# A change to a kernel

A Trainium2 kernel in raw Bass. Each change is traced through the code before it is run; then its result is given, and at the end why.

## The inputs

From the reference program:

~~~python
D_MODEL = 1024
BATCH = 1
SEQ = 128
DEPTH = 1
DEC_BATCH = 1
DEC_SEQ = 2048
PAST_LEN = 128
GRID_W = 64
MIX_W = D_MODEL
ATT_W = MIX_W // 2
RET_W = MIX_W - ATT_W
HEAD_DIM = 64
N_Q_HEADS = ATT_W // HEAD_DIM
N_KV_HEADS = 2
Q_PER_KV = N_Q_HEADS // N_KV_HEADS
KV_W = N_KV_HEADS * HEAD_DIM
N_RET_HEADS = 4
RET_DV = RET_W // N_RET_HEADS
RET_DK = RET_DV // 2
RET_QK_W = N_RET_HEADS * RET_DK
ROPE_THETA = 10000.0
Q_BLOCK = 128
RET_CHUNK = 128
N_EXPERTS = 16
EXPERT_FF = 1024
CAPACITY_FACTOR = 2
EPS = 1e-6
IN_COLS = ATT_W + 2 * KV_W + 2 * RET_QK_W + 2 * RET_W
SPLIT_POINTS = (ATT_W, ATT_W + KV_W, ATT_W + 2 * KV_W, ATT_W + 2 * KV_W + RET_QK_W,
                ATT_W + 2 * KV_W + 2 * RET_QK_W, ATT_W + 2 * KV_W + 2 * RET_QK_W + RET_W)
kernel_name = 'hymba_dit_retention_ec_step'
_drawn_inputs = setup_inputs
def setup_inputs(seed: int = 0) -> dict:
    key = jax.random.key(seed)
    ks = jax.random.split(key, 24)
    f32 = jnp.float32
    def nrm(k, shape, scale):
        return jax.random.normal(k, shape, f32) * scale
    base_decay = np.log(-np.log(1.0 - 2.0 ** (-5.0 - np.arange(N_RET_HEADS)))).astype(np.float32)
    return {
        'x_prompt': nrm(ks[0], (BATCH, SEQ, D_MODEL), 1.0),
        'x_sample': nrm(ks[1], (DEC_BATCH, DEC_SEQ, D_MODEL), 1.0),
        'cache_attn_k': nrm(ks[2], (DEC_BATCH, DEPTH, PAST_LEN, N_KV_HEADS, HEAD_DIM), 1.0),
        'cache_attn_v': nrm(ks[3], (DEC_BATCH, DEPTH, PAST_LEN, N_KV_HEADS, HEAD_DIM), 1.0),
        'state_ret': nrm(ks[4], (DEC_BATCH, DEPTH, 2, N_RET_HEADS, RET_DK, RET_DV), 0.5),
        'c': nrm(ks[5], (DEC_BATCH, D_MODEL), 1.0),
        'c_ctx': nrm(ks[6], (D_MODEL,), 1.0),
        'w_mod': nrm(ks[7], (DEPTH, D_MODEL, 6 * D_MODEL), D_MODEL ** -0.5),
        'b_mod': nrm(ks[8], (DEPTH, 6 * D_MODEL), 0.02),
        'norm1_w': 1.0 + nrm(ks[9], (DEPTH, D_MODEL), 0.02),
        'norm2_w': 1.0 + nrm(ks[10], (DEPTH, D_MODEL), 0.02),
        'w_in': nrm(ks[11], (DEPTH, D_MODEL, IN_COLS), D_MODEL ** -0.5),
        'q_norm_w': 1.0 + nrm(ks[12], (DEPTH, HEAD_DIM), 0.02),
        'k_norm_w': 1.0 + nrm(ks[13], (DEPTH, HEAD_DIM), 0.02),
        'ret_decay_logit': jnp.asarray(base_decay)[None, None, :] + nrm(ks[14], (DEPTH, 2, N_RET_HEADS), 0.1),
        'ret_gn_w': 1.0 + nrm(ks[15], (DEPTH, N_RET_HEADS, RET_DV), 0.02),
        'w_out': nrm(ks[16], (DEPTH, MIX_W, D_MODEL), MIX_W ** -0.5),
        'w_router': nrm(ks[17], (DEPTH, D_MODEL, N_EXPERTS), D_MODEL ** -0.5),
        'w_gate': nrm(ks[18], (DEPTH, N_EXPERTS, D_MODEL, EXPERT_FF), D_MODEL ** -0.5),
        'w_up': nrm(ks[19], (DEPTH, N_EXPERTS, D_MODEL, EXPERT_FF), D_MODEL ** -0.5),
        'w_down': nrm(ks[20], (DEPTH, N_EXPERTS, EXPERT_FF, D_MODEL), EXPERT_FF ** -0.5),
        'norm_f_w': 1.0 + nrm(ks[21], (D_MODEL,), 0.02),
    }
def setup_inputs(seed=0):
    import zlib
    import numpy as np
    out = dict(_drawn_inputs(seed))
    spreads = {}
    factors = {'cache_attn_k': 4.216,
     'cache_attn_v': 4.998,
     'state_ret': 3.215,
     'q_norm_w': 5.374,
     'k_norm_w': 8.168,
     'ret_gn_w': 12.875,
     'norm_f_w': 7.618,
     'norm2_w': 4.208}
    for name, (base, spread) in spreads.items():
        noise = np.random.default_rng([zlib.crc32(name.encode()), seed]).standard_normal(out[name].shape)
        drawn = base * np.exp(spread * noise) if base else spread * noise
        out[name] = __import__('jax').numpy.asarray(drawn.astype(out[name].dtype))
    for name, factor in factors.items():
        out[name] = (out[name] * factor).astype(out[name].dtype)
    return out
~~~

## The kernel

This version passes the check below. Parts that the changes do not touch are left out, as marked.

~~~python
from contextlib import ExitStack
import concourse.bass as bass
from concourse import mybir
P = 128
D = 1024
DC = D // P
T_LAT = 2048
NT = T_LAT // P
T_CTX = 128
NTA = NT + 1
GRID_W = 64
HD = 64
NQ = 8
NKV = 2
QPK = NQ // NKV
NH = NQ + NKV
ATT_W = NQ * HD
KV_W = NKV * HD
RH = 4
DK = 64
DV = 128
RQK = RH * DK
RET_W = RH * DV
IN_COLS = ATT_W + 2 * KV_W + 2 * RQK + 2 * RET_W
QK_W = ATT_W + KV_W
REST_W = IN_COLS - QK_W
NE = 16
FF = 1024
FC = FF // P
CAP = 2 * T_LAT // NE
CAP_CTX = 2 * T_CTX // NE
SLOTS = CAP + CAP_CTX
EPS = 1e-6
# ... lines 34 to 37 left out
I32 = mybir.dt.int32
# ... lines 39 to 48 left out
class Core:
    def __init__(self, nc, ctx):
        self.nc, self.ctx = nc, ctx
        self.own = []
    def sb(self, name, shape, dt=F32):
        return self.ctx.enter_context(self.nc.sbuf_tensor(name, shape, dt))
    def ps(self, name, shape, dt=F32):
        return self.ctx.enter_context(self.nc.psum_tensor(name, shape, dt))
    def sem(self, name):
        self.own.append(self.ctx.enter_context(self.nc.semaphore(name)))
        return self.own[-1]
    def clear(self):
        with self.nc.Block() as block:
            @block.sync
            def _(sp):
                for sem in self.own:
                    self.nc.sync.sem_clear(sem)
    def sems(self, name, n):
        return [self.sem(f"{name}_{i}") for i in range(n)]
# ... lines 68 to 71 left out
def conditioning_and_projection_weights(nc, g, w_hi, w_lo, a):
    with ExitStack() as ctx:
# ... lines 74 to 76 left out
        NB = 4
        rows = k.sb("m_rows", [NV, P])
# ... lines 79 to 81 left out
        raw = [k.sb(f"m_raw{i}", [P, IN_COLS]) for i in range(2)]
# ... lines 83 to 91 left out
        block = blocks.enter_context(nc.Block())
        @block.sync
        def _(sp):
            for n, (v, at) in enumerate([(a["b_mod"][0], 0), (a["norm1_w"][0], NORM1), (a["norm2_w"][0], NORM2),
                                         (a["c"][0], COND), (a["c_ctx"], COND + DC)]):
                m = v.shape[0] // P
                sp.dma_start(rows[at:at + m, :], v.rearrange("(k p) -> k p", p=P)).then_inc(rows_in, 16)
            for b in range(NB):
                sp.dma_start(wm[b][:, :, :], wmod_v[0, b]).then_inc(wm_in[b], 16)
            with sp.Fori(1, NG // NB) as q:
                for b in range(NB):
                    sp.wait_ge(wm_used[b], q)
                    sp.dma_start(wm[b][:, :, :], wmod_v[bass.ds(q, 1), b].rearrange("a p k n -> (a p) k n"))\
                      .then_inc(wm_in[b], 16)
        @block.gpsimd
        def _(pool):
            nc.gpsimd.memset(g["ident"][:, :], 0.0).then_inc(ident_in, 1)
            pool.wait_ge(ident_in, 1)
            nc.gpsimd.affine_select(out=g["ident"][:, :], in_=g["ident"][:, :], compare_op=ALU.not_equal, fill=1.0,
                                    base=0, pattern=[[-1, P]], channel_multiplier=1).then_inc(ident_ok, 1)
        @block.tensor
        def _(pe):
            pe.wait_ge(rows_in, 80)
            pe.wait_ge(ident_ok, 1)
            nc.tensor.transpose(ps_cols[:, :], rows[:, :], g["ident"][0:NV, 0:NV]).then_inc(cols_t, 1)
            pe.wait_ge(c_ok, 1)
            for q in range(NG // NB):
                for b in range(NB):
                    pe.wait_ge(wm_in[b], 16 * (q + 1))
                    for h in range(GC // P):
                        e = (q * NB + b) * (GC // P) + h
                        for c in range(DC):
                            mm = nc.tensor.matmul(ps_mod[:, e, :], wm[b][:, c, h * P:(h + 1) * P], cc[:, c, :],
                                                  start=(c == 0), stop=(c == DC - 1))
                    mm.then_inc(wm_used[b], 1)
        @block.scalar
        def _(act):
            def load(c):
                act.dma_start(raw[c % 2][:, :], a["w_in"][0, c * P:(c + 1) * P, :]).then_inc(raw_in[c % 2], 16)
            load(0)
            load(1)
            act.wait_ge(cols_ok, 1)
            nc.scalar.activation(ce[:, :, :], cols[:, COND:COND + 2 * DC].rearrange("p (s k) -> p k s", s=2), ACT.Exp, scale=-1.0)\
                .then_inc(ce_ok, 1)
            for c in range(DC):
                act.wait_ge(raw_in[c % 2], 16 * (c // 2 + 1))
                nc.scalar.activation(w_hi[:, c, :], raw[c % 2][:, :], ACT.Copy).then_inc(hi_ok, 1)
                if c + 2 < DC:
                    act.wait_ge(lo_ok, c + 1)
                    load(c + 2)
        @block.vector
        def _(dve):
            dve.wait_ge(cols_t, 1)
            nc.vector.tensor_copy(cols[:, :], ps_cols[:, :]).then_inc(cols_ok, 1)
            dve.wait_ge(ce_ok, 1)
            nc.vector.tensor_scalar(ce[:, :, :], ce[:, :, :], 1.0, None, ALU.add).then_inc(c_step, 1)
            dve.wait_ge(c_step, 1)
            nc.vector.reciprocal(ce[:, :, :], ce[:, :, :]).then_inc(c_step, 1)
            dve.wait_ge(c_step, 2)
            nc.vector.tensor_tensor(cc[:, :, :], ce[:, :, :], cols[:, COND:COND + 2 * DC].rearrange("p (s k) -> p k s", s=2),
                                    ALU.mult).then_inc(c_ok, 1)
            for c in range(DC):
                dve.wait_ge(hi_ok, c + 1)
                nc.vector.tensor_tensor(w_lo[:, c, :], raw[c % 2][:, :], w_hi[:, c, :].bitcast(F32), ALU.subtract)\
                    .then_inc(lo_ok, 1)
            for b in range(NB):
                dve.wait_ge(wm_used[b], NG // NB)
            nc.vector.tensor_tensor(g["mod"][:, 0:EARLY, :], ps_mod[:, :, :],
                                    cols[:, 0:EARLY].rearrange("p (e o) -> p e o", o=1).broadcast_to([P, EARLY, 2]),
                                    ALU.add).then_inc(mod_ok, 1)
            dve.wait_ge(mod_ok, 1)
            nc.vector.tensor_scalar(g["gain"][:, 0, :, :], g["mod"][:, SCALE1:SCALE1 + DC, :], 1.0, None, ALU.add).then_inc(mod_ok, 1)
            dve.wait_ge(mod_ok, 2)
            nc.vector.tensor_tensor(g["gain"][:, 0, :, :], g["gain"][:, 0, :, :],
                                    cols[:, NORM1:NORM1 + DC].rearrange("p (e o) -> p e o", o=1).broadcast_to([P, DC, 2]),
                                    ALU.mult).then_inc(mod_ok, 1)
        blocks.close()
        k.clear()
def project(nc, g, w_hi, w_lo, a, s):
    with ExitStack() as ctx:
# ... lines 172 to 174 left out
        junk = k.sb("p_junk", [P, D], BF16)
        ss, ms, rs = (k.sb(f"p_{n}", [P, 2]) for n in ("ss", "ms", "rs"))
        half = k.sb("p_half", [P, NH])
# ... lines 178 to 190 left out
        x_in, rope_in = k.sems("p_x_in", 2), k.sems("p_rope_in", 2)
        w_row_in = k.sem("p_w_row_in")
        sq, mean, rstd = k.sem("p_sq"), k.sem("p_mean"), k.sem("p_rstd")
# ... lines 194 to 206 left out
        block = blocks.enter_context(nc.Block())
# ... lines 208 to 276 left out
        def _(pe):
            def turn(h, j, i):
                pe.wait_ge(xn, i + 1)
                pe.wait_ge(modulated, i * DC)
                for c in range(DC):
                    t = nc.tensor.transpose(psT[:, c, :], x[j][:, c * P:(c + 1) * P], g["ident"][:, :])
                    if c % 4 == 3:
                        t.then_inc(turned, 1)
            def groups(h, j, i, which):
                for n in which:
                    at, w = GROUPS[n]
                    pe.wait_ge(ev[n], i)
                    if n == 0:
                        pe.wait_ge(hi_ok, i + 1)
                        pe.wait_ge(lo_ok, i + 1)
                    for c in range(DC):
                        last = three_pass(nc, psP[n][:, 0:w], h_hi[j][:, c, :], h_lo[j][:, c, :],
                                          w_hi[:, c, at:at + w], w_lo[:, c, at:at + w], c == 0, c == DC - 1)
                    last.then_inc(mm[n], 1)
            turn(0, 0, 0)
            def body(h, j, i):
                groups(h, j, i, (0, 1, 2))
                if not is_ctx(i):
                    turn(*lane(h, j, 1), i + 1)
                groups(h, j, i, (3, 4))
            over_tiles(pe, body)
        @block.scalar
        def _(act):
            def square(h, j, i):
                act.wait_ge(x_in[j], (h + 1) * 16)
                act.wait_ge(sq, i)
                act.wait_ge(mean, i)
                nc.scalar.activation(junk[:, :], x[j][:, :], ACT.Square, accum_out=ss[:, 0:1]).then_inc(sq, 1)
# ... lines 310 to 381 left out
        def _(pool):
# ... lines 383 to 389 left out
            def body(h, j, i):
# ... lines 391 to 405 left out
                if not is_ctx(i):
                    pool.wait_ge(q_w, i + 1)
                    for half_at in range(2):
                        dst = t2[:, :, :].rearrange("p h (r x f) -> p h r x f", r=2, x=2)
# ... lines 410 to 435 left out
def retention(nc, g, a, s):
    with ExitStack() as ctx:
# ... lines 438 to 449 left out
        half = k.sb("r_half", [P, RH])
# ... lines 451 to 462 left out
        junk = k.sb("r_junk", [P, DV], BF16)
# ... lines 464 to 482 left out
        y_ok, c_t, c_ok = (k.sem(f"r_{n}") for n in ("y_ok", "c_t", "c_ok"))
        c_out = k.sems("r_c_out", 2)
        blocks = ctx.enter_context(ExitStack())
        block = blocks.enter_context(nc.Block())
# ... lines 487 to 513 left out
        def _(sp):
# ... lines 515 to 555 left out
            def store(h, off):
                sp.wait_ge(c_ok, 2 * h + off + 1)
                sp.dma_start(rows_of(s["ct"], h, off)[:, 4 * P:], cT[off % 2][:, :, :].rearrange("p c t -> p (c t)"))\
                  .then_inc(c_out[off % 2], 16)
# ... lines 560 to 609 left out
        def _(act):
# ... lines 611 to 633 left out
            def body(h, off):
# ... lines 635 to 638 left out
                for hh in range(RH):
                    if hh > 0 or not known(h, off, 0):
                        act.wait_ge(oss_ok, i * RH + hh)
                    nc.scalar.activation(junk[:, :], ps_o[off % 2][:, hh, :], ACT.Square,
                                         accum_out=oss[:, hh:hh + 1]).then_inc(oss_ok, 1)
# ... lines 644 to 841 left out
KEY_TILES = NT + 1
# ... lines 843 to 855 left out
def attention(nc, g, a, s):
    with ExitStack() as ctx:
# ... lines 858 to 875 left out
        sums, total_s, rsum = k.sb("a_sums", [P, 2, 3]), k.sb("a_total", [P, 2]), k.sb("a_rsum", [P, NQ])
# ... lines 877 to 881 left out
        ps_t = [k.ps(f"a_ps_t{i}", [P, 4, P]) for i in range(2)]
# ... lines 883 to 898 left out
        block = blocks.enter_context(nc.Block())
# ... lines 900 to 966 left out
        def _(sp):
# ... lines 968 to 1002 left out
            def store(t):
                dst = s["ct"][t] if isinstance(t, int) else s["ct"][bass.ds(t, 1)].rearrange("a p n -> (a p) n")
                sp.dma_start(dst[:, 0:4 * P], attT[:, :, :].rearrange("p c t -> p (c t)")).then_inc(att_out, 16)
# ... lines 1006 to 1008 left out
        def _(pool):
            nc.gpsimd.memset(fold[:, :], 0.0).then_inc(fold_ok, 1)
            for half_at in range(2):
                pool.wait_ge(fold_ok, half_at + 1)
                nc.gpsimd.affine_select(out=fold[:, :], in_=fold[:, :], compare_op=ALU.not_equal, fill=1.0,
                                        base=-half_at * HD, pattern=[[-1, HD]], channel_multiplier=1).then_inc(fold_ok, 1)
        @block.tensor
        def _(pe):
# ... lines 1017 to 1066 left out
            def value(t, grp, piece, uses_before):
# ... lines 1068 to 1075 left out
                for c in kts:
                    src = CTX_KEYS if ctx_tile else c
                    for part in (pT_hi, pT_lo):
                        first = piece == 0 and c == kts[0] and part is pT_hi
                        last = part is pT_lo and c == KEY_TILES - 1
# ... lines 1081 to 1145 left out
        def _(act):
# ... lines 1147 to 1167 left out
            def exps(i, h, seg):
# ... lines 1169 to 1173 left out
                nc.scalar.activation(seg_probs(i, h, seg), seg_scores(seg, seg_width(i, seg)), ACT.Exp,
                                     bias=nm[:, h % 2:h % 2 + 1], scale=scale,
                                     accum_out=sums[:, h % 2, seg:seg + 1]).then_inc(exped[seg], 1)
            def leave(i, h, kind, n, b, before):
# ... lines 1178 to 1181 left out
                elif kind == "q":
                    act.wait_ge(filled[b], before + 1)
                    nc.scalar.activation(qT[:, n * 4:n * 4 + 4, :], ps_t[b][:, :, :], ACT.Copy).then_inc(emptied[b], 1)
                elif kind == "out":
# ... lines 1186 to 1188 left out
                    nc.scalar.activation(attT[:, 2 * n:2 * n + 2, :], ps_t[b][:, 0:2, :], ACT.Copy).then_inc(emptied[b], 1)
# ... lines 1190 to 1222 left out
        def _(dve):
            def key_tile(h, off):
# ... lines 1225 to 1227 left out
                row = kv_row[j][:, :].rearrange("p (w v o f) -> p w v o f", w=2, v=NKV, o=1)
# ... lines 1229 to 1258 left out
            def total(i, h):
                n = i * NQ + h
                dve.wait_ge(exped[segs_of(i)[-1]], n + 1)
                nc.vector.reduce_sum(total_s[:, h % 2:h % 2 + 1], sums[:, h % 2, min(segs_of(i)):3], AX).then_inc(sum_ok, 1)
# ... lines 1263 to 1274 left out
            def keep_modulation(i, n, b, before):
                dve.wait_ge(filled[b], before + 1)
                if n == 1:
                    half = halves[:, :, :, :].rearrange("p e s w -> p (e s) w")
                    out = half[:, i, :] if isinstance(i, int) else half[:, bass.ds(i, 1), :].rearrange("p a w -> p (a w)")
                    nc.vector.tensor_copy(out, ps_t[b][0:HALF, 0, 0:2]).then_inc(emptied[b], 1)
# ... lines 1281 to 1287 left out
                nc.vector.tensor_tensor(out, ps_t[b][:, 0, 0:2], bias.broadcast_to([P, 2]), ALU.add).then_inc(emptied[b], 1)
            def second_gain():
# ... lines 1290 to 1296 left out
                nc.vector.tensor_tensor(scale, scale, g["cols"][:, SCALE2:SCALE2 + DC].rearrange("p (e o) -> p e o", o=1)
                                        .broadcast_to([P, DC, 2]), ALU.add).then_inc(whole, 1)
# ... lines 1299 to 1302 left out
                nc.vector.tensor_tensor(g["gain"][:, 1, :, :], g["gain"][:, 1, :, :],
                                        g["cols"][:, NORM2:NORM2 + DC].rearrange("p (e o) -> p e o", o=1)
                                        .broadcast_to([P, DC, 2]), ALU.mult).then_inc(gain_ok, 1)
# ... lines 1306 to 1338 left out
def output_projection(nc, g, a, s):
    with ExitStack() as ctx:
        k = Core(nc, ctx)
        w_hi, w_lo = k.sb("o_w_hi", [P, DC, D], F32R), k.sb("o_w_lo", [P, DC, D], F32R)
        RAW = 4
        raw = [k.sb(f"o_raw{i}", [P, D]) for i in range(RAW)]
# ... lines 1345 to 1350 left out
        x1 = [k.sb(f"o_x1{i}", [P, D]) for i in range(2)]
        xn = [k.sb(f"o_xn{i}", [P, D]) for i in range(2)]
        hT = k.sb("o_hT", [P, DC, P])
        junk = k.sb("o_junk", [P, D], BF16)
        ss, ms, rs, half = (k.sb(f"o_{n}", [P, 1]) for n in ("ss", "ms", "rs", "half"))
# ... lines 1356 to 1358 left out
        ps_t = k.ps("o_ps_t", [P, DC, P])
        ps_r = k.ps("o_ps_r", [P, NE])
        raw_in, wr_in, w_hi_ok, w_lo_ok = k.sems("o_raw_in", RAW), k.sem("o_wr_in"), k.sem("o_w_hi_ok"), k.sem("o_w_lo_ok")
        gate_mm, gate_ok, half_ok = k.sem("o_gate_mm"), k.sem("o_gate_ok"), k.sem("o_half_ok")
        c_in, x_in, c_hi_ok, c_lo_ok = k.sems("o_c_in", 2), k.sems("o_x_in", 2), k.sem("o_c_hi_ok"), k.sem("o_c_lo_ok")
        mixed, gated, x1_ok, sq_ok, ms_ok, rs_ok, xn_ok = (
            k.sem(f"o_{n}") for n in ("mixed", "gated", "x1_ok", "sq_ok", "ms_ok", "rs_ok", "xn_ok"))
        turned, modulated, routed, mx_ok, nm_ok, ex_ok, er_ok, aff_ok = (
            k.sem(f"o_{n}") for n in ("turned", "modulated", "routed", "mx_ok", "nm_ok", "ex_ok", "er_ok", "aff_ok"))
        x1_out, xn_out = k.sems("o_x1_out", 2), k.sems("o_xn_out", 2)
        blocks = ctx.enter_context(ExitStack())
        block = blocks.enter_context(nc.Block())
# ... lines 1371 to 1375 left out
        def _(sp):
            for c in range(DC):
                if c >= RAW:
                    sp.wait_ge(w_lo_ok, c - RAW + 1)
                sp.dma_start(raw[c % RAW][:, :], a["w_out"][0, c * P:(c + 1) * P, :]).then_inc(raw_in[c % RAW], 16)
# ... lines 1381 to 1387 left out
            def load_x(h, off):
                if exists(h, off - 2):
                    sp.wait_ge(x1_ok, 2 * h + off - 1)
                sp.dma_start(x[off % 2][:, :], a["x_prompt"][0] if known(h, off, NT) else pick(x_v, h, off))\
                  .then_inc(x_in[off % 2], 16)
# ... lines 1393 to 1396 left out
            def body(h, off):
# ... lines 1398 to 1402 left out
                sp.dma_start(pick(s["x1"], h, off), x1[off % 2][:, :]).then_inc(x1_out[off % 2], 16)
# ... lines 1404 to 1410 left out
        def _(pool):
            nc.gpsimd.memset(half[:, :], -0.5).then_inc(half_ok, 1)
            pool.wait_ge(half_ok, 1)
            def body(h, off):
                pool.wait_ge(ms_ok, 2 * h + off + 1)
                nc.gpsimd.tensor_tensor(rs[:, :], ms[:, :], half[:, :], ALU.pow).then_inc(rs_ok, 1)
            over_pairs(pool, body, HEAD, PAIRS, TAIL)
        @block.tensor
        def _(pe):
# ... lines 1420 to 1427 left out
            def mix(h, off, n):
# ... lines 1429 to 1436 left out
                for c in range(DC):
                    if known(h, off, 0) and n == 0:
                        pe.wait_ge(w_hi_ok, c + 1)
                        pe.wait_ge(w_lo_ok, c + 1)
# ... lines 1441 to 1473 left out
        def _(act):
            for c in range(DC):
                act.wait_ge(raw_in[c % RAW], 16 * (c // RAW + 1))
                nc.scalar.activation(w_hi[:, c, :], raw[c % RAW][:, :], ACT.Copy).then_inc(w_hi_ok, 1)
# ... lines 1478 to 1484 left out
            def exps(h, off):
# ... lines 1486 to 1489 left out
                nc.scalar.activation(ex[:, :], ps_r[:, :], ACT.Exp, bias=nm[:, :], accum_out=es[:, :]).then_inc(ex_ok, 1)
            def body(h, off):
# ... lines 1492 to 1498 left out
                if not known(h, off, 0):
                    act.wait_ge(sq_ok, i)
                    act.wait_ge(ms_ok, i)
                nc.scalar.activation(junk[:, :], x1[j][:, :], ACT.Square, accum_out=ss[:, :]).then_inc(sq_ok, 1)
# ... lines 1503 to 1512 left out
        def _(dve):
# ... lines 1514 to 1516 left out
            for c in range(DC):
                dve.wait_ge(w_hi_ok, c + 1)
                nc.vector.tensor_tensor(w_lo[:, c, :], raw[c % RAW][:, :], w_hi[:, c, :].bitcast(F32), ALU.subtract)\
                    .then_inc(w_lo_ok, 1)
# ... lines 1521 to 1541 left out
            def body(h, off):
# ... lines 1543 to 1551 left out
                dve.wait_ge(x_in[j], (h + off // 2 + 1) * 16)
                nc.vector.tensor_tensor(x1[j][:, :], x1[j][:, :], x[j][:, :], ALU.add).then_inc(x1_ok, 1)
# ... lines 1554 to 1557 left out
                dve.wait_ge(sq_ok, i + 1)
                if not known(h, off, 0):
                    dve.wait_ge(rs_ok, i)
                nc.vector.tensor_scalar(ms[:, :], ss[:, :], 1.0 / D, EPS, ALU.mult, ALU.add).then_inc(ms_ok, 1)
                if exists(h, off - 1):
                    affinities(h, off - 1)
                dve.wait_ge(rs_ok, i + 1)
                nc.vector.tensor_scalar(xn[j][:, :], x1[j][:, :], rs[:, :], None, ALU.mult).then_inc(xn_ok, 1)
# ... lines 1566 to 1570 left out
def selection(nc, g, a, s):
    with ExitStack() as ctx:
# ... lines 1573 to 1579 left out
        part = k.sb("s_part", [P, 2], BF16)
# ... lines 1581 to 1619 left out
        block = blocks.enter_context(nc.Block())
        @block.sync
        def _(sp):
            for e in range(DC):
                sp.dma_start(wm[:, e, :, :], wmod_v[GATE2 + e]).then_inc(wm_in, 16)
# ... lines 1625 to 1630 left out
        def _(pool):
            for r in range(N_SEARCH + 1):
                nc.gpsimd.memset(bits_i[:, r:r + 1], (1 << N_SEARCH) >> (r + 1)).then_inc(bits_ok, 1)
            nc.gpsimd.iota(dist[:, :], [[1, P]], base=P, channel_multiplier=-1).then_inc(bits_ok, 1)
            nc.gpsimd.memset(ones_f[:, :], 1.0).then_inc(made, 1)
            pool.wait_ge(made, 1)
            nc.gpsimd.affine_select(out=upto_f[:, :], in_=ones_f[:, :], compare_op=ALU.is_ge, fill=0.0, base=0,
                                    pattern=[[1, P]], channel_multiplier=-1).then_inc(made, 1)
            nc.gpsimd.iota(iota_i[:, :], [[1, CAP]], base=0, channel_multiplier=0).then_inc(made, 1)
            nc.gpsimd.iota(row_i[:, :], [[0, 1]], base=0, channel_multiplier=1).then_inc(made, 1)
            nc.gpsimd.iota(tile_i[:, :, :], [[1, NTA], [0, NE]], base=0, channel_multiplier=0).then_inc(made, 1)
        @block.tensor
        def _(pe):
# ... lines 1644 to 1649 left out
            def count(r):
# ... lines 1651 to 1653 left out
                nc.tensor.matmul(ps_cnt[:, 0:2], same[:, :], part[:, :], start=False, stop=True).then_inc(counted, 1)
# ... lines 1655 to 1660 left out
            PLAIN, SHARE = 14, DC // 2
            for r in range(N_SEARCH):
# ... lines 1663 to 1665 left out
                if r >= PLAIN:
                    e, half_at = (r - PLAIN) // 2, (r - PLAIN) % 2
# ... lines 1668 to 1686 left out
            def lists(h, off):
# ... lines 1688 to 1699 left out
                nc.tensor.matmul(ps_got[j][2][0:CAP_CTX, 0:NVAL], hot_c[j][:, :], vals(NT), start=True, stop=True).then_inc(hot_mm, 1)
            over_pairs(pe, lists, 2, (NE - 2) // 2, 0)
        @block.vector
        def _(dve):
# ... lines 1704 to 1708 left out
            nc.vector.memset(less_cap[:, 0:1], -float(CAP)).then_inc(up, 1)
            nc.vector.memset(less_cap[:, 1:2], -float(CAP_CTX)).then_inc(up, 1)
            nc.vector.memset(cap[:, 0:NE], float(CAP)).then_inc(up, 1)
            nc.vector.memset(cap[:, NE:W], float(CAP_CTX)).then_inc(up, 1)
            nc.vector.memset(part[:, :], 0.0).then_inc(up, 1)
# ... lines 1714 to 1720 left out
            nc.vector.tensor_copy(cand[:, :], bits_i[:, 0:1].broadcast_to([P, 2])).then_inc(up, 1)
# ... lines 1722 to 1729 left out
            def search(r):
                nc.vector.tensor_scalar(ge[:, :, :], affT[:, 0:2, :], cf[:, 0:1], None, ALU.is_ge, ALU.add,
                                        accum_out=part[:, 0:1]).then_inc(part_ok, 1)
                nc.vector.tensor_scalar(ge_c[:, :], affT[0:NE, 2, :], cf[0:NE, 1:2], None, ALU.is_ge, ALU.add,
                                        accum_out=part[0:NE, 1:2]).then_inc(part_ok, 1)
# ... lines 1735 to 1745 left out
            nc.vector.tensor_tensor(g["mod"][:, GATE2:6 * DC, :], ps_mod[:, :].rearrange("p (e w) -> p e w", w=2),
                                    g["cols"][:, GATE2:6 * DC].rearrange("p (e o) -> p e o", o=1).broadcast_to([P, DC, 2]),
                                    ALU.add).then_inc(mod_ok, 1)
# ... lines 1749 to 1769 left out
            nc.vector.tensor_tensor(sel[:, :, :], sel[:, :, :], gt[:, :, :], ALU.add).then_inc(pre_in, 1)
# ... lines 1771 to 1795 left out
            def marks(h, off):
# ... lines 1797 to 1799 left out
                for t in range(NTA):
                    at = slot[:, t, e:e + 1] if isinstance(e, int) else slot[:, t, bass.ds(e, 1)]
                    out = hot[j][:, t, :] if t < NT else hot_c[j][:, :]
                    nc.vector.tensor_scalar(out, iota_b[:, 0:out.shape[1]], at, None, ALU.is_equal).then_inc(hot_ok, 1)
# ... lines 1804 to 1809 left out
            link(nc.vector.scalar_tensor_tensor(out=rest[:, 0:3, :].rearrange("p h e -> p e h"), in0=got[:, :, :, 1], scalar=float(P),
                                                in1=got[:, :, :, 0], op0=ALU.mult, op1=ALU.add))
            link(nc.vector.tensor_copy(g["token"][:, :, :].rearrange("p e h -> p h e"), rest[:, 0:3, :]))
            link(nc.vector.tensor_tensor(g["gates"][:, :, :], got[:, :, :, 2], got[:, :, :, 3], ALU.add))
            link(nc.vector.tensor_tensor(g["gates"][:, :, :], g["gates"][:, :, :], got[:, :, :, 4], ALU.add))
        blocks.close()
        k.clear()
def experts(nc, g, a, s):
    with ExitStack() as ctx:
        k = Core(nc, ctx)
        BC = 256
        RING = 4
        PER = 3 * FF // BC
        AHEAD = 3
        ROWS = [P, P, CAP_CTX]
        raw = [k.sb(f"e_raw{i}", [P, DC, BC]) for i in range(RING)]
        w_hi = [k.sb(f"e_w_hi{i}", [P, DC, BC], F32R) for i in range(RING)]
        w_lo = [k.sb(f"e_w_lo{i}", [P, DC, BC], F32R) for i in range(RING)]
        xg = k.sb("e_xg", [P, 3, D])
        xT = k.sb("e_xT", [P, DC, SLOTS])
        x_hi, x_lo = k.sb("e_x_hi", [P, DC, SLOTS], F32R), k.sb("e_x_lo", [P, DC, SLOTS], F32R)
        act_g = [k.sb(f"e_act{i}", [P, SLOTS]) for i in range(2)]
        hT = k.sb("e_hT", [P, 2, SLOTS])
# ... lines 1833 to 1838 stand in the diff
        w_in, w_hi_ok, w_lo_ok, used = k.sems("e_w_in", RING), k.sem("e_w_hi_ok"), k.sem("e_w_lo_ok"), k.sem("e_used")
        x_turned, xT_ok, x_hi_ok, x_lo_ok = (k.sem(f"e_{n}") for n in ("x_turned", "xT_ok", "x_hi_ok", "x_lo_ok"))
# ... lines 1841 to 1846 stand in the diff
        assert NP % BANKS == 0 and PER % RING == 0
        SUMS_AFTER = {0: (0, 1), 1: (2, 3), 2: (4, 5)}
        ROWS_AFTER = {3: (0, 1), 4: (2, 3), 5: (4, 5), 7: (6, 7)}
        def over_experts(eng, body):
            body(0, False)
            with eng.Fori(1, NE - 1) as e:
                body(e, False)
            body(NE - 1, True)
        def weights(n, e):
            w = (a["w_gate"], a["w_up"])[n % 2] if n < 8 else a["w_down"]
            b = n // 2 if n < 8 else n - 8
            w = w[0, e] if isinstance(e, int) else w[0, bass.ds(e, 1)].rearrange("a k n -> (a k) n")
            return w.rearrange("(c p) n -> p c n", p=P)[:, :, b * BC:(b + 1) * BC]
        @block.sync
        def _(sp):
            def body(e, last):
                for n in range(PER):
                    if n >= RING:
                        sp.wait_ge(w_lo_ok, e * PER + n - RING + 1)
                    else:
                        sp.wait_ge(w_lo_ok, e * PER + n - RING + 1)
                    sp.dma_start(raw[n % RING][:, :, :], weights(n, e)).then_inc(w_in[n % RING], 16)
            for n in range(PER):
                if n >= RING:
                    sp.wait_ge(w_lo_ok, n - RING + 1)
# ... lines 1872 to 1877 stand in the diff
            x1_rows = s["x1"].rearrange("t p d -> (t p) d")
            def gather(e):
                if e:
                    pool.wait_ge(x_turned, e * DC)
                for n, m in enumerate(ROWS):
# ... lines 1883 to 1901 stand in the diff
                b = c % 2
                if c == 0:
                    pe.wait_ge(xg_in, (e + 1) * 48)
                if c >= 2:
                    pe.wait_ge(xT_ok, e * 2 * DC + (c - 1) * 2)
                elif not (isinstance(e, int) and e <= 1):
                    pe.wait_ge(yg_ok, (e - 1) * 6)
                elif e == 1:
                    pe.wait_ge(xT_ok, 2 * DC)
                for n, m in enumerate(ROWS):
                    ins = nc.tensor.transpose(ps_t[b][:, n * P:n * P + m], xg[0:m, n, c * P:(c + 1) * P],
                                              g["ident"][0:m, 0:m])
                ins.then_inc(x_turned, 1)
            def turn_sums(e, q):
                n, half_at = q // 2, q % 2
                m = ROWS[n]
# ... lines 1918 to 1920 left out
                if q >= 2:
                    pe.wait_ge(yg_ok, e * 6 + q - 1)
                for c in range(4):
                    ins = nc.tensor.transpose(ps_t[q % 2][0:m, c * P:(c + 1) * P], yT[:, half_at * 4 + c, n * P:n * P + m],
                                              g["ident"][:, :])
                ins.then_inc(y_turned, 1)
            def load_products(e, n, x_h, x_l):
                pe.wait_ge(w_hi_ok, e * PER + n + 1)
                pe.wait_ge(w_lo_ok, e * PER + n + 1)
                for half_at in range(2):
                    q = 2 * n + half_at
                    free_bank(e, q)
                    for c in range(DC):
# ... lines 1934 to 1936 left out
                        r = slice(half_at * P, (half_at + 1) * P)
                        ins = three_pass(nc, ps[q % BANKS][:, 0:SLOTS], w_hi[n % RING][:, c, r], w_lo[n % RING][:, c, r],
# ... lines 1939 to 1967 left out
        def _(act):
            def split(e, n):
                act.wait_ge(w_in[n % RING], (e * (PER // RING) + n // RING + 1) * 16)
                if not (isinstance(e, int) and e == 0 and n < RING):
                    act.wait_ge(mm_done, (e * PER + n - RING + 1) * 2)
                nc.scalar.activation(w_hi[n % RING][:, :, :], raw[n % RING][:, :, :], ACT.Copy).then_inc(w_hi_ok, 1)
            def rows(e, c):
                if c == 0 and not (isinstance(e, int) and e == 0):
                    act.wait_ge(x_lo_ok, e)
                act.wait_ge(x_turned, e * DC + c + 1)
                for lo, hi, who in ((0, CAP, LAT), (CAP, SLOTS, CTX)):
                    nc.scalar.activation(xT[:, c, lo:hi], ps_t[c % 2][:, lo:hi], ACT.Identity,
# ... lines 1980 to 1988 left out
            for c in range(DC):
                rows(0, c)
            rows_hi(0)
            def body(e, last):
                for n in range(PER):
                    if not (last and n + AHEAD >= PER):
                        split(e, n + AHEAD)
                    if not last:
                        for c in ROWS_AFTER.get(n - 1, ()):
                            rows(e + 1, c)
                        if n == 8:
                            rows_hi(e + 1)
                    if n < 8 and n % 2 == 0:
                        for half_at in range(2):
                            q = 2 * n + half_at
                            act.wait_ge(mm_done, e * NP + q + 1)
                            act.wait_ge(prod_ok, e * FC + n if isinstance(n, int) else 0)
                            nc.scalar.activation(act_g[half_at][:, :], ps[q % BANKS][:, 0:SLOTS], ACT.Silu).then_inc(silu_ok, 1)
                    elif n < 8:
                        act.wait_ge(prod_ok, e * FC + n + 1)
                        nc.scalar.activation(h_hi[:, n - 1:n + 1, :], hT[:, :, :], ACT.Copy).then_inc(h_hi_ok, 1)
                    else:
                        for half_at in range(2):
                            q = 2 * n + half_at
                            c = q - 2 * FC
                            act.wait_ge(mm_done, e * NP + q + 1)
                            if c == 0:
                                act.wait_ge(y_turned, e * 6)
# ... lines 2017 to 2023 stand in the diff
                dve.wait_ge(w_hi_ok, e * PER + n + 1)
                nc.vector.tensor_tensor(w_lo[n % RING][:, :, :], raw[n % RING][:, :, :], w_hi[n % RING][:, :, :].bitcast(F32),
                                        ALU.subtract).then_inc(w_lo_ok, 1)
            def rows(e):
                dve.wait_ge(x_hi_ok, e + 1)
                nc.vector.tensor_tensor(x_lo[:, :, :], xT[:, :, :], x_hi[:, :, :].bitcast(F32), ALU.subtract).then_inc(x_lo_ok, 1)
            for n in range(AHEAD):
                split(0, n)
            rows(0)
            def sums(e, q):
                n, half_at = q // 2, q % 2
                m = ROWS[n]
                if q == 0 and not (isinstance(e, int) and e == 0):
                    dve.wait_ge(y_out, e * 48)
# ... lines 2038 to 2045 stand in the diff
                        split(e, n + AHEAD)
                    if not (isinstance(e, int) and e == 0):
                        for q in SUMS_AFTER.get(n - 1, ()):
                            sums(e - 1, q)
                    if n < 8 and n % 2:
                        dve.wait_ge(h_lo_ok, e * 4 + n // 2)
                        for half_at in range(2):
                            q = 2 * n + half_at
                            dve.wait_ge(mm_done, e * NP + q + 1)
                            dve.wait_ge(silu_ok, e * FC + n + half_at)
                            nc.vector.tensor_tensor(hT[:, half_at, :], act_g[half_at][:, :], ps[q % BANKS][:, 0:SLOTS], ALU.mult)\
                                .then_inc(prod_ok, 1)
                        dve.wait_ge(h_hi_ok, e * 4 + n // 2 + 1)
                        nc.vector.tensor_tensor(h_lo[:, n - 1:n + 1, :], hT[:, :, :], h_hi[:, n - 1:n + 1, :].bitcast(F32),
# ... lines 2060 to 2125 stand in the diff
         "ct": nc.dram_tensor("s_ct", (NTA + 1, P, D), F32).ap(),
         "x1": nc.dram_tensor("s_x1", (NTA, P, D), F32).ap(),
         "xn": nc.dram_tensor("s_xn", (NTA, P, D), F32).ap(),
         "ret": nc.dram_tensor("s_ret", (NTA + 1, P, REST_W - KV_W), F32).ap()}
    with ExitStack() as ctx:
        k = Core(nc, ctx)
        g = {"ident": k.sb("ident", [P, P]), "mod": k.sb("mod", [P, 6 * DC, 2]),
             "cols": k.sb("cols", [P, NV]), "cc": k.sb("cc", [P, DC, 2]),
             "gain": k.sb("gain", [P, 2, DC, 2]), "aff": k.sb("aff", [P, NTA, NE]),
             "token": k.sb("token", [P, NE, 3], I32), "gates": k.sb("gates", [P, NE, 3]),
             "xg_in": k.sem("e_xg_in"), "y_out": k.sem("e_y_out")}
        with ExitStack() as c2:
            k2 = Core(nc, c2)
            w_hi = k2.sb("w_in_hi", [P, DC, IN_COLS], F32R)
            w_lo = k2.sb("w_in_lo", [P, DC, IN_COLS], F32R)
            conditioning_and_projection_weights(nc, g, w_hi, w_lo, a)
            project(nc, g, w_hi, w_lo, a, s)
        retention(nc, g, a, s)
        attention(nc, g, a, s)
# ... lines 2145 to 2151 stand in the diff
_OUTS = [("y_prompt", (1, T_CTX, D)), ("y_sample", (1, T_LAT, D)), ("new_attn_k", (1, 1, T_CTX, NKV, HD)),
         ("new_attn_v", (1, 1, T_CTX, NKV, HD)), ("new_ret_state", (1, 1, 2, RH, DK, DV))]
def rope_table():
    import numpy as np
    nf = HD // 4
    freqs = (1.0 / (np.float32(10000.0) ** (np.arange(nf, dtype=np.float32) / np.float32(nf)))).astype(np.float32)
    at = np.arange(T_LAT)
    pos = np.stack([at // GRID_W, at % GRID_W], 1).astype(np.float32)
    ang = (pos[:, :, None] * freqs).astype(np.float32)
    cos, sin = np.cos(ang), np.sin(ang)
    return np.ascontiguousarray(np.stack([np.stack([cos, cos], 2).reshape(T_LAT, HD),
                                          np.stack([-sin, sin], 2).reshape(T_LAT, HD)], 1).astype(np.float32))
def kernel(**inputs):
# ... lines 2165 to 2172 left out
    for name, v in arrays.items():
        a[name[3:]] = nc.dram_tensor(name, v.shape, mybir.dt.from_np(v.dtype), kind="ExternalInput").ap()
    for name, shape in _OUTS:
        a[name] = nc.dram_tensor(f"out_{name}", shape, F32, kind="ExternalOutput").ap()
# ... lines 2177 to 2179 left out
~~~

## The check

Each version is built for the chip and then run in the instruction-level simulator with its race detector on. The run must end, and the outputs must be finite and agree with the reference within bounds. A version can fail by a data race, a semaphore race, a deadlock, NaN or inf, wrong values, a read of memory that it has not written, or a refusal by the build. The simulator fills memory that was never written with NaN and refuses most reads of bytes that still belong to an earlier tile. The race detector takes semaphore waits and drains, with what follows from them, as order. Queue order serves between TensorE's matmuls and transposes, except in the row-tile case below; on another engine it does not order a compute instruction's write after an earlier compute instruction's read, whatever the distance. It also counts as data races, when nothing orders them, two engines on one PSUM bank and 32-partition quadrant, reads included; two matmuls from different row tiles of one tiling mode into one bank and quadrant; and two Pool instructions in which different Q7 cores both read or both write the same 16 partitions, the cores being counted from each operand's start partition. A wait on an engine's compute instruction covers its earlier compute instructions. Most reads of SBUF or PSUM bytes last written under another tensor's name are refused, padding included.

## Change 1, to the kernel above

~~~diff
--- before.py
+++ after.py
@@ -1833,6 +1833,14 @@
         h_hi, h_lo = k.sb("e_h_hi", [P, FC, SLOTS], F32R), k.sb("e_h_lo", [P, FC, SLOTS], F32R)
         yT = k.sb("e_yT", [P, DC, SLOTS])
         yg = k.sb("e_yg", [P, 3, D])
+        OWN, NB, LAST = 4, 8, NE - 1
+        x1_row = [k.sb(f"f_x{i}", [P, D])[:, :] for i in range(OWN)]
+        x1_row += [raw[n][:, c:c + DC // 2, :].rearrange("p c n -> p (c n)") for n in range(2) for c in (0, DC // 2)]
+        junk = k.sb("f_junk", [P, D], BF16)
+        wf = k.sb("f_w", [P, D])
+        half = k.sb("f_half", [P, 1])
+        ctx_row = k.sb("f_ctx_row", [P, 1], I32)
+        ss, ms, rs = (k.sb(f"f_{n}", [P, NTA + 3]) for n in ("ss", "ms", "rs"))
         BANKS = 6
         ps = [k.ps(f"e_ps{i}", [P, 512]) for i in range(BANKS)]
         ps_t = [k.ps(f"e_ps_t{i}", [P, 512]) for i in range(2)]
@@ -1841,6 +1849,10 @@
         xg_in, y_out = g["xg_in"], g["y_out"]
         mm_done, silu_ok, prod_ok, h_hi_ok, h_lo_ok = (k.sem(f"e_{n}") for n in ("mm_done", "silu_ok", "prod_ok", "h_hi_ok", "h_lo_ok"))
         yT_ok, y_turned, yg_ok = (k.sem(f"e_{n}") for n in ("yT_ok", "y_turned", "yg_ok"))
+        wf_in, x1_in, rows_out, lists_out = k.sem("f_w_in"), k.sems("f_x1_in", NB), k.sems("f_rows_out", NB), k.sem("f_lists_out")
+        half_ok, ctx_row_ok = k.sem("f_half_ok"), k.sem("f_ctx_row_ok")
+        sq_ok, ms_ok, rs_ok, normed = (k.sem(f"f_{n}") for n in ("sq_ok", "ms_ok", "rs_ok", "normed"))
+        NORM_AFTER = {6: (0, 1), 7: (2, 3), 8: (4, 5, 6), 9: (7, 8, 9), 10: (10, 11, 12), 11: (13, 14, 15, 16)}
         blocks = ctx.enter_context(ExitStack())
         block = blocks.enter_context(nc.Block())
         NP = 3 * FF // P
@@ -1872,6 +1884,22 @@
                 sp.dma_start(raw[n % RING][:, :, :], weights(n, 0)).then_inc(w_in[n % RING], 16)
             with sp.Fori(1, NE) as e:
                 body(e, False)
+            def load_rows(i):
+                if i >= NB:
+                    sp.wait_ge(rows_out[i % NB], 16 * (i // NB))
+                sp.dma_start(x1_row[i % NB], s["x1"][i]).then_inc(x1_in[i % NB], 16)
+            sp.dma_start(wf[:, :], a["norm_f_w"].rearrange("(o d) -> o d", o=1).broadcast_to([P, D])).then_inc(wf_in, 16)
+            sp.wait_ge(y_out, LAST * 48)
+            for i in range(NB):
+                if i >= OWN:
+                    sp.wait_ge(w_lo_ok, LAST * PER + PER - RING + 1 + (i - OWN) // 2)
+                load_rows(i)
+            for i in range(NTA):
+                sp.wait_ge(normed, i + 1)
+                dst = a["y_prompt"][0] if i == NT else a["y_sample"][0, i * P:(i + 1) * P, :]
+                sp.dma_start(dst, x1_row[i % NB]).then_inc(rows_out[i % NB], 16)
+                if i >= 2 and i - 2 + NB < NTA:
+                    load_rows(i - 2 + NB)
         @block.gpsimd
         def _(pool):
             xn_rows = s["xn"].rearrange("t p d -> (t p) d")
@@ -1883,19 +1911,49 @@
                     pool.indirect_dma_start(xg[0:m, n, :], None, xn_rows,
                                             bass.IndirectOffsetOnAxis(ap=g["token"][0:m, e, n:n + 1], axis=0)).then_inc(xg_in, 16)
             def scatter(e):
-                pool.wait_ge(yg_ok, (e + 1) * 6)
                 if e:
                     pool.wait_ge(y_out, e * 48)
                 for n, m in enumerate(ROWS):
+                    pool.wait_ge(yg_ok, e * 6 + 2 * n + 2)
                     pool.indirect_dma_start(x1_rows, bass.IndirectOffsetOnAxis(ap=g["token"][0:m, e, n:n + 1], axis=0),
                                             yg[0:m, n, :], None, compute_op=ALU.add).then_inc(y_out, 16)
+            def power(i, rows=P):
+                pool.wait_ge(ms_ok, i + 1)
+                nc.gpsimd.tensor_tensor(rs[0:rows, i:i + 1], ms[0:rows, i:i + 1], half[0:rows, :], ALU.pow).then_inc(rs_ok, 1)
+            def scatter_out(n):
+                m = ROWS[n]
+                pool.wait_ge(normed, NTA + n + 1)
+                if n < 2:
+                    dst, row = a["y_sample"][0], g["token"][0:m, LAST, n:n + 1]
+                else:
+                    dst, row = a["y_prompt"][0], ctx_row[0:m, 0:1]
+                pool.indirect_dma_start(dst, bass.IndirectOffsetOnAxis(ap=row, axis=0), yg[0:m, n, :], None)\
+                    .then_inc(lists_out, 16)
+            nc.gpsimd.memset(half[:, :], -0.5).then_inc(half_ok, 1)
             gather(0)
             gather(1)
-            for e in range(NE):
+            for e in range(LAST):
                 if e + 2 < NE:
                     gather(e + 2)
                 scatter(e)
-            pool.wait_ge(y_out, NE * 48)
+            pool.wait_ge(x_turned, NE * DC)
+            pool.wait_ge(y_out, LAST * 48)
+            for n, m in enumerate(ROWS):
+                pool.indirect_dma_start(xg[0:m, n, :], None, x1_rows,
+                                        bass.IndirectOffsetOnAxis(ap=g["token"][0:m, LAST, n:n + 1], axis=0)).then_inc(xg_in, 16)
+            pool.wait_ge(half_ok, 1)
+            for i in range(NTA):
+                power(i)
+            power(NTA)
+            power(NTA + 1)
+            for b in range(NB):
+                pool.wait_ge(rows_out[b], 16 * ((NTA + NB - 1 - b) // NB))
+            pool.wait_ge(ctx_row_ok, 1)
+            scatter_out(0)
+            power(NTA + 2, CAP_CTX)
+            scatter_out(1)
+            scatter_out(2)
+            pool.wait_ge(lists_out, 48)
         @block.tensor
         def _(pe):
             def turn_rows(e, c):
@@ -2017,7 +2075,18 @@
                             for lo, hi, who in ((0, CAP, LAT), (CAP, SLOTS, CTX)):
                                 nc.scalar.activation(yT[:, c, lo:hi], ps[q % BANKS][:, lo:hi], ACT.Copy,
                                                      scale=g["mod"][:, GATE2 + c, who:who + 1]).then_inc(yT_ok, 1)
+                    if last:
+                        for i in NORM_AFTER.get(n, ()):
+                            act.wait_ge(x1_in[i % NB], 16 * (i // NB + 1))
+                            square(i, x1_row[i % NB])
+            def square(i, rows):
+                m = rows.shape[0]
+                act.wait_ge(sq_ok, i)
+                nc.scalar.activation(junk[0:m, :], rows, ACT.Square, accum_out=ss[0:m, i:i + 1]).then_inc(sq_ok, 1)
             over_experts(act, body)
+            for n, m in enumerate(ROWS):
+                act.wait_ge(yg_ok, LAST * 6 + 2 * n + 2)
+                square(NTA + n, yg[0:m, n, :])
         @block.vector
         def _(dve):
             def split(e, n):
@@ -2038,8 +2107,21 @@
                 dve.wait_ge(y_turned, e * 6 + q + 1)
                 gate = g["gates"][0:m, e, n:n + 1] if isinstance(e, int) else \
                     g["gates"][0:m, bass.ds(e, 1), n:n + 1].rearrange("p a n -> p (a n)")
-                nc.vector.tensor_scalar(yg[0:m, n, half_at * 512:(half_at + 1) * 512], ps_t[q % 2][0:m, :], gate, None, ALU.mult)\
-                    .then_inc(yg_ok, 1)
+                part = slice(half_at * 512, (half_at + 1) * 512)
+                if isinstance(e, int) and e == LAST:
+                    dve.wait_ge(xg_in, (NE + 1) * 48)
+                    nc.vector.scalar_tensor_tensor(out=yg[0:m, n, part], in0=ps_t[q % 2][0:m, :], scalar=gate, in1=xg[0:m, n, part],
+                                                   op0=ALU.mult, op1=ALU.add).then_inc(yg_ok, 1)
+                    return
+                nc.vector.tensor_scalar(yg[0:m, n, part], ps_t[q % 2][0:m, :], gate, None, ALU.mult).then_inc(yg_ok, 1)
+            def mean(i, m=P):
+                dve.wait_ge(sq_ok, i + 1)
+                nc.vector.tensor_scalar(ms[0:m, i:i + 1], ss[0:m, i:i + 1], 1.0 / D, EPS, ALU.mult, ALU.add).then_inc(ms_ok, 1)
+            def norm(i, rows):
+                m = rows.shape[0]
+                dve.wait_ge(rs_ok, i + 1)
+                nc.vector.scalar_tensor_tensor(out=rows, in0=rows, scalar=rs[0:m, i:i + 1], in1=wf[0:m, :],
+                                               op0=ALU.mult, op1=ALU.mult).then_inc(normed, 1)
             def body(e, last):
                 for n in range(PER):
                     if not (last and n + AHEAD >= PER):
@@ -2060,66 +2142,27 @@
                                                 ALU.subtract).then_inc(h_lo_ok, 1)
                     if n == 8 and not last:
                         rows(e + 1)
+                    if last:
+                        for i in NORM_AFTER.get(n, ()):
+                            mean(i)
+                            if i:
+                                norm(i - 1, x1_row[(i - 1) % NB])
+            nc.vector.tensor_scalar(ctx_row[0:CAP_CTX, :], g["token"][0:CAP_CTX, LAST, 2:3], -float(T_LAT), None, ALU.add)\
+                .then_inc(ctx_row_ok, 1)
+            dve.wait_ge(wf_in, 16)
             over_experts(dve, body)
-            for q in range(6):
-                sums(NE - 1, q)
+            norm(NTA - 1, x1_row[(NTA - 1) % NB])
+            for n, m in enumerate(ROWS):
+                sums(LAST, 2 * n)
+                sums(LAST, 2 * n + 1)
+                if n:
+                    mean(NTA + n - 1, ROWS[n - 1])
+            norm(NTA, yg[0:P, 0, :])
+            mean(NTA + 2, CAP_CTX)
+            norm(NTA + 1, yg[0:P, 1, :])
+            norm(NTA + 2, yg[0:CAP_CTX, 2, :])
         blocks.close()
         k.clear()
-def final_norm(nc, g, a, s):
-    with ExitStack() as ctx:
-        k = Core(nc, ctx)
-        B = 4
-        x = [k.sb(f"f_x{i}", [P, D]) for i in range(B)]
-        y = [k.sb(f"f_y{i}", [P, D]) for i in range(B)]
-        junk = k.sb("f_junk", [P, D], BF16)
-        w = k.sb("f_w", [P, D])
-        half = k.sb("f_half", [P, 1])
-        ss, ms, rs = (k.sb(f"f_{n}", [P, B]) for n in ("ss", "ms", "rs"))
-        w_in, x_in, y_out, half_ok = k.sem("f_w_in"), k.sems("f_x_in", B), k.sems("f_y_out", B), k.sem("f_half_ok")
-        sq_ok, ms_ok, rs_ok, y_ok = (k.sem(f"f_{n}") for n in ("sq_ok", "ms_ok", "rs_ok", "y_ok"))
-        block = ctx.enter_context(nc.Block())
-        @block.sync
-        def _(sp):
-            sp.dma_start(w[:, :], a["norm_f_w"].rearrange("(o d) -> o d", o=1).broadcast_to([P, D])).then_inc(w_in, 16)
-            for i in range(NTA):
-                if i >= B:
-                    sp.wait_ge(y_ok, i - B + 1)
-                sp.dma_start(x[i % B][:, :], s["x1"][i]).then_inc(x_in[i % B], 16)
-        @block.gpsimd
-        def _(pool):
-            nc.gpsimd.memset(half[:, :], -0.5).then_inc(half_ok, 1)
-            pool.wait_ge(half_ok, 1)
-            for i in range(NTA):
-                b = slice(i % B, i % B + 1)
-                pool.wait_ge(ms_ok, i + 1)
-                nc.gpsimd.tensor_tensor(rs[:, b], ms[:, b], half[:, :], ALU.pow).then_inc(rs_ok, 1)
-        @block.scalar
-        def _(act):
-            def store(i):
-                act.wait_ge(y_ok, i + 1)
-                dst = a["y_prompt"][0] if i == NT else a["y_sample"][0, i * P:(i + 1) * P, :]
-                act.dma_start(dst, y[i % B][:, :]).then_inc(y_out[i % B], 16)
-            for i in range(NTA):
-                act.wait_ge(x_in[i % B], 16 * (i // B + 1))
-                act.wait_ge(sq_ok, i)
-                nc.scalar.activation(junk[:, :], x[i % B][:, :], ACT.Square, accum_out=ss[:, i % B:i % B + 1]).then_inc(sq_ok, 1)
-                if i >= 1:
-                    store(i - 1)
-            store(NT)
-            for b in range(B):
-                act.wait_ge(y_out[b], 16 * ((NTA + B - 1 - b) // B))
-        @block.vector
-        def _(dve):
-            dve.wait_ge(w_in, 16)
-            for i in range(NTA):
-                b = slice(i % B, i % B + 1)
-                dve.wait_ge(sq_ok, i + 1)
-                nc.vector.tensor_scalar(ms[:, b], ss[:, b], 1.0 / D, EPS, ALU.mult, ALU.add).then_inc(ms_ok, 1)
-                dve.wait_ge(rs_ok, i + 1)
-                if i >= B:
-                    dve.wait_ge(y_out[i % B], 16 * (i // B))
-                nc.vector.scalar_tensor_tensor(out=y[i % B][:, :], in0=x[i % B][:, :], scalar=rs[:, b], in1=w[:, :],
-                                               op0=ALU.mult, op1=ALU.mult).then_inc(y_ok, 1)
 def build(nc, a):
     s = {"q": nc.dram_tensor("s_q", (NTA + 1, P, ATT_W), F32).ap(),
          "kv": nc.dram_tensor("s_kv", (NTA + 1, P, 2 * KV_W), F32).ap(),
@@ -2145,7 +2188,6 @@
         output_projection(nc, g, a, s)
         selection(nc, g, a, s)
         experts(nc, g, a, s)
-        final_norm(nc, g, a, s)
 _INS = ["x_prompt", "x_sample", "cache_attn_k", "cache_attn_v", "state_ret", "c", "c_ctx", "w_mod", "b_mod",
         "norm1_w", "norm2_w", "w_in", "q_norm_w", "k_norm_w", "ret_decay_logit", "ret_gn_w", "w_out", "w_router",
         "w_gate", "w_up", "w_down", "norm_f_w"]
~~~

### Trace

**Step 1. The diff in order.**
- Hunk 1 adds SBUF tensors: four own rows `f_x0..3`, `junk`, `wf`, `half`, `ctx_row`, and `ss, ms, rs` of width 20. Rows 4 to 7 are views of `raw[0]` and `raw[1]`.
- Hunk 2 adds semaphores `wf_in`, `x1_in[8]`, `rows_out[8]`, `lists_out`, `half_ok`, `ctx_row_ok`, `sq_ok`, `ms_ok`, `rs_ok`, `normed`, and the table `NORM_AFTER`.
- Hunk 3 (SP): after the weight loop, the load of `wf`, the row loads and the row stores.
- Hunk 4 (Pool): a wait per piece in `scatter`, no scatter for expert 15, a gather of x1 rows into `xg`, the powers, and `scatter_out` to the outputs.
- Hunk 5 (ACT): squares in the last body and after it.
- Hunk 6 (DVE): `sums` for expert 15 adds `xg`; `mean` and `norm` are defined.
- Hunk 7 (DVE): norms in the last body, `ctx_row`, a wait on `wf_in` and the tail; `final_norm` is removed.
- Hunk 8 drops its call.

**Step 2. Space.** `raw`, `w_hi`, `w_lo`: 3 × 32768 = 98304 B. `xg` 12288, `xT` 9216, `x_hi` and `x_lo` 18432, `act_g` 2304, `hT` 2304, `h_hi` and `h_lo` 18432, `yT` 9216, `yg` 12288. That makes 182784. The new tensors take 16384 + 2048 + 4096 + 8 + 240 = 22776. The outer tensors take 512 + 384 + about 320 (`NV` is not printed; the loads fill 80 columns) + 64 + 128 + 1088 + 192 + 192 = 2880. The total is 208440 B. The Trainium skill's SBUF page gives about 208 KiB usable, 212992 B. About 4.5 KB remains, so it fits with modest padding.

**Step 3. Are the borrowed `raw` halves free?** The last use of `raw[0]` is chunk n=8 of expert 15. Its split brings `w_lo_ok` to 15·12+9 = 189. For i=4 and 5 the wait is 180+12−4+1+0 = 189; for i=6 and 7 it is 190, the split of n=9. The DVE split itself waits on `w_hi_ok`, so the ACT read is covered. The waits match both readers.

**Step 4. Row ring.** Row 8 is loaded at SP trip i=2, after `normed` ≥ 3 and `rows_out[0]` ≥ 16. Row 16 is loaded at trip 10, after `normed` ≥ 11 and `rows_out[0]` ≥ 32. `norm(10)` follows `mean(11)`, while ACT reaches row 16 only after row 15, so this ring has no cycle. The last waits on `rows_out` are 16·((24−b)//8): 48 for b=0 and 32 for the others, equal to the stores made.

**Step 5. Where does `wf` come from, and who waits for it?** The only writer is SP's `sp.dma_start(wf[:, :], ...).then_inc(wf_in, 16)`. It stands after
`for n in range(PER): ... sp.dma_start(raw[n % RING]...)` and after `with sp.Fori(1, NE) as e: body(e, False)`.
So SP must issue all 16 × 12 weight loads before it issues this DMA. DVE's only wait is `dve.wait_ge(wf_in, 16)`, placed directly before `over_experts(dve, body)`, thus before DVE's body for expert 0.

**Step 6. Can SP get through its weight loads without DVE's body?** By hand:
- DVE runs `for n in range(AHEAD): split(0, n)` with `AHEAD = 3`, so `w_lo_ok` reaches 3. It runs `rows(0)`, issues `ctx_row`, then stops at `wf_in` = 0.
- SP loads n=0, 1, 2, 3 with no wait.
- n=4 waits `w_lo_ok` ≥ 1, n=5 waits ≥ 2, n=6 waits ≥ 3; all pass.
- n=7 waits `w_lo_ok` ≥ 4. The fourth increment is `split(0, 3)`, called as `split(e, n + AHEAD)` at n=0 of DVE's body, behind the stopped wait.

Could another engine raise `w_lo_ok`? The printed `.then_inc(w_lo_ok, 1)` of this phase is only in DVE's `split`; ACT's split raises `w_hi_ok`. Could another increment meet `wf_in`? It is a fresh semaphore with one increment. SP waits for DVE and DVE waits for SP.

**Step 7. Does placement rescue it?** The `wf` load is at the level of `def load_rows`, outside the `Fori` and behind it in SP's stream. An engine runs its own stream in program order, and a DMA issued after a blocked wait is never issued. No schedule gets past this point.

**Step 8. The other engines at the stop.** ACT splits n=3 of expert 0 (`w_in[3]` is loaded), then stalls on later products. PE stops when it needs `w_lo_ok` ≥ 4. Pool finishes `gather(0)`, may gather expert 1 once `x_turned` reaches 8, then waits on `yg_ok` ≥ 2, which DVE never gives. Nothing frees the pair.

**Step 9. Remaining places.** In `scatter`, piece n waits for `e*6 + 2n + 2`, exactly its two halves. The last gather into `xg` follows `x_turned` ≥ 128 and `y_out` ≥ 720, and DVE waits for 17·48 = 816: consistent. The new `scalar_tensor_tensor` has one PSUM tensor input, within the PSUM page's limit of one. `scatter_out` follows every row store and `normed` 18, 19, 20. In the tail, `power(18)` comes before `scatter_out(0)`, and `mean(19)` comes before `norm(18)`, so no second cycle is there. `ctx_row` subtracts 2048 exactly, and Pool waits on `ctx_row_ok`.

**Step 10. Weighing.** The slots, counts, space and output order hold. The cycle of steps 5 and 6 is met in expert 0, on every schedule, before any square, `mean` or `norm` of the final norm runs. The forecast is a deadlock: SP at `w_lo_ok` ≥ 4 against DVE at `wf_in` ≥ 16.

Verdict before the run: it deadlocks (chance of passing: 2 in 100).

### Result

The version deadlocked.

~~~text
DeadlockException: Deadlock detected!
simulate(): machine quiescent with 6 timeline(s) still parked — deadlock:
  Core 0: DVE waits for SP, SP waits for DVE.
  The program has branches, so an instruction said to be still to come may never run.
  Core 0: DVE is stuck at I-14343 (EventSemaphore, just before kernel.py:2094): f_w_in (Sem126) is 0 and must be >= 16. SP I-11079 (DMACopy, kernel.py:1891) would add 16, but comes 36 instructions after I-10999, where SP is stuck.
  Core 0: SP is stuck at I-10999 (DMACopy, kernel.py:1884): e_w_lo_ok (Sem140) is 3 and must be >= 4. DVE I-14344 (TensorTensor, kernel.py:2094) would add 1, but comes 1 instruction after I-14343, where DVE is stuck; 32 more instructions would add to it.
  Core 0: PE is stuck at I-11762 (EventSemaphore, just before kernel.py:69): e_w_lo_ok (Sem140) is 3 and must be >= 4. DVE I-14344 (TensorTensor, kernel.py:2094) would add 1, but comes 1 instruction after I-14343, where DVE is stuck; 32 more instructions would add to it.
  Core 0: PL is stuck at I-11169 (RegisterMove, just before kernel.py:1911): e_x_turned (Sem138) is 8 and must be >= 16. PE I-11816 (Matmult, kernel.py:1970) would add 1, but comes 52 instructions after I-11762, where PE is stuck; 15 more instructions would add to it.
  Core 0: ACT is stuck at I-13811 (Activation, kernel.py:2067): e_prod_ok (Sem132) is 0 and must be >= 2. DVE I-14350 (TensorTensor, kernel.py:2138) would add 1, but comes 4 instructions after I-14343, where DVE is stuck; 23 more instructions would add to it.
~~~

## Trying a fix

Steps 5 and 6 found this fault: DVE is stuck at `f_w_in` 0, needing 16, and SP at `e_w_lo_ok` 3, needing 4. The `wf` load must precede SP's first wait on `w_lo_ok`; issued there, it leaves DVE's wait unchanged.

~~~diff
--- before.py
+++ after.py
@@ -1879,4 +1879,5 @@
                         sp.wait_ge(w_lo_ok, e * PER + n - RING + 1)
                     sp.dma_start(raw[n % RING][:, :, :], weights(n, e)).then_inc(w_in[n % RING], 16)
+            sp.dma_start(wf[:, :], a["norm_f_w"].rearrange("(o d) -> o d", o=1).broadcast_to([P, D])).then_inc(wf_in, 16)
             for n in range(PER):
                 if n >= RING:
@@ -1889,5 +1890,4 @@
                     sp.wait_ge(rows_out[i % NB], 16 * (i // NB))
                 sp.dma_start(x1_row[i % NB], s["x1"][i]).then_inc(x1_in[i % NB], 16)
-            sp.dma_start(wf[:, :], a["norm_f_w"].rearrange("(o d) -> o d", o=1).broadcast_to([P, D])).then_inc(wf_in, 16)
             sp.wait_ge(y_out, LAST * 48)
             for i in range(NB):
~~~

The `wf` load now has no wait in front of it, so `wf_in` reaches 16 and `split(0, 3)` can raise `w_lo_ok` to 4. The load keeps its own tensor and single increment, so space and counts stay as they were. What remains is a fault in the final-norm code that never ran: the borrowed `raw` halves, the row ring or the tail. Their waits match on a recount, so a pass is likely. Chance of passing: 86 in 100.

The patched version passed the check.

The pass confirms that the early load clears the cycle and that the final-norm code that was never reached before agrees with the reference; the patched version was not run on a chip. It cures the fault and gives up no part of the change. "must precede SP's first wait" is too strong: SP's waits for 1 to 3 pass, so only the wait for 4 matters. DVE's wait could move into `norm` instead: its first call comes after `split(15, 9)`, which brings `w_lo_ok` to 190, and SP's last weight load needs only 188.

## Why change 1 failed

A stream issues nothing behind its blocked wait; the message confirms it. So a wait is safe only if its producer can be reached without work queued behind that wait. In the removed `final_norm` DVE's first wait was for this load too, but its SP stream began with the load. A chip would hang too: unsatisfiable waits are the first cause of a hang in the Trainium skill's "Debugging Trainium Hangs". Not run there.

The trace in hindsight. The forecast was right. Step 6 decided it, and its numbers recount. Step 8 is false on Pool: "then waits on `yg_ok` ≥ 2". The loop calls `gather(e + 2)` before `scatter(e)`, so at e=0 Pool meets `gather(2)`, which needs `x_turned` ≥ 16. The message shows it parked there with the value 8. The same step's stop of PE is confirmed, and its loose stall of ACT is made exact as `prod_ok` ≥ 2.

Step 2 also has wrong sizes, which it did not need for its verdict: `SLOTS` is 256 + 16 = 272, so `xT` and `yT` take 8704 B each, not 9216, each `hi`/`lo` pair 17408 B, not 18432, and `act_g` and `hT` 2176 B each, not 2304. Its first sum is then 179456 B and its total 205112 B, which leaves about 7.9 KB, not 4.5 KB. It estimated the unprinted `NV` as about 80; the build got through, which settles the space doubt.

The patched version's pass fits steps 3, 4 and 9 on borrowed rows, ring and tail, in the simulator alone.

To carry over. When a separate phase is merged into a longer one, place each moved wait against the producer's new position in its own stream, and run the first trips to see whether that producer needs work queued behind the wait.
